# A change to a kernel

A Trainium2 kernel in raw Bass. Each change is traced through the code before it is run; then its result is given, and at the end why.

## The inputs

From the reference program:

~~~python
D_MODEL = 1024
BATCH = 1
SEQ = 256
DEPTH = 2
CTX_LEN = 256
GRID_W = 64
EPS = 1e-6
SSM_WIDTH = 512
SSM_GROUP = 16
SSM_GROUPS = SSM_WIDTH // SSM_GROUP
SSM_STATE = 64
DT_MIN = 0.001
DT_MAX = 0.1
RET_WIDTH = 512
RET_HEADS = 4
RET_HEAD_DIM = RET_WIDTH // RET_HEADS
RET_CHUNK = 128
ROPE_BASE = 10000.0
PEER_HEADS = 8
PEER_NKEYS = 128
PEER_EXPERTS = PEER_NKEYS * PEER_NKEYS
PEER_DKEY = 128
PEER_TOPK = 16
PEER_BLOCK = 128
IN_COLS = SSM_WIDTH + 4 * RET_WIDTH + 2 * D_MODEL
IN_SPLITS = (SSM_WIDTH, SSM_WIDTH + RET_WIDTH, SSM_WIDTH + 2 * RET_WIDTH,
             SSM_WIDTH + 3 * RET_WIDTH, SSM_WIDTH + 4 * RET_WIDTH,
             SSM_WIDTH + 4 * RET_WIDTH + D_MODEL)
kernel_name = "hybrid_s5_retention_peer_diffusion_trunk"
~~~

The reference program's inputs, by name, type and shape:

~~~text
x: float32 [1, 256, 1024]
c: float32 [1, 1024]
ctx: float32 [1, 256, 1024]
c_ctx: float32 [1024]
w_mod: float32 [2, 1024, 6144]
b_mod: float32 [2, 6144]
norm1_g: float32 [2, 1024]
norm2_g: float32 [2, 1024]
w_in: float32 [2, 1024, 4608]
ssm_B_re: float32 [2, 32, 64, 16]
ssm_B_im: float32 [2, 32, 64, 16]
ssm_C_re: float32 [2, 32, 16, 64]
ssm_C_im: float32 [2, 32, 16, 64]
ssm_D: float32 [2, 512]
ssm_lam_re_f: float32 [2, 32, 64]
ssm_lam_im_f: float32 [2, 32, 64]
ssm_log_dt_f: float32 [2, 32]
ssm_lam_re_b: float32 [2, 32, 64]
ssm_lam_im_b: float32 [2, 32, 64]
ssm_log_dt_b: float32 [2, 32]
w_ssm_glu: float32 [2, 512, 2048]
ret_decay_f: float32 [2, 4]
ret_decay_b: float32 [2, 4]
w_ret_up: float32 [2, 512, 1024]
w_out: float32 [2, 1024, 1024]
peer_w_q: float32 [2, 1024, 1024]
peer_sub_keys: float32 [2, 8, 2, 128, 64]
peer_u: float32 [2, 16384, 1024]
peer_v: float32 [2, 16384, 1024]
final_norm_g: float32 [1024]
~~~

## The kernel

This version passes the check below. Parts that the changes do not touch are left out, as marked.

~~~python
import math
from contextlib import ExitStack
import concourse.bass as bass
import numpy as np
from concourse import mybir
P = 128
DM = 1024
KD = DM // P
CTX, SEQ = 256, 256
TL = CTX + SEQ
DEPTH = 2
SSM = 512
# ... lines 13 to 15 left out
GRID_W = 64
EPS = 1e-6
NH, NK, TOPK = 8, 128, 16
# ... lines 19 to 25 left out
MOD_UNITS = 24
# ... lines 27 to 39 left out
C_SEL = 658
C_POW, C_DIAG = 660, 677
C_PAIR = 693
C_N = 757
# ... lines 44 to 47 left out
N_N = 376
# ... lines 49 to 64 left out
MOD_PARTS = {("route", 0, 1): (0, 2), ("route", 0, 0): (2, 5), ("route", 1, 1): (5, 6)}
MOD_W = MOD_UNITS // 6
def next_mod(stage):
    return list(MOD_PARTS).index(stage) if stage in MOD_PARTS else None
def mod_units(stage):
    s0, s1 = MOD_PARTS.get(stage, (0, 0))
    return MOD_W * (s1 - s0)
EARLY, LATE = 2 * MOD_UNITS // 6, 3 * MOD_UNITS // 6
# ... lines 73 to 96 left out
    for st in STAGES:
# ... lines 98 to 128 left out
        self.eng, self.sem, self.n, self.extra = eng, sem, 0, None
# ... lines 130 to 142 left out
def build_program(nc, a, until=None):
    stages = STAGES if until is None else STAGES[:until]
    ctx = ExitStack()
    with ctx:
        def sb(name, shape, dt=F32, on=ctx):
            return on.enter_context(nc.sbuf_tensor(name, shape, dt))
        def sem(name):
            return ctx.enter_context(nc.semaphore(name))
        lend = ExitStack()
        xT = sb("xT", [P, KD, TL], on=lend)
# ... lines 153 to 160 left out
        cst = sb("cst", [P, C_N])
        par = sb("par", [P, N_N])
        s5p = sb("s5p", [P, 6, LANES])
        lg = sb("lg", [P, DEPTH * 2 * RH])
        modT = sb("modT", [P, DEPTH, 6, KD, 2])
# ... lines 166 to 173 left out
        cond0 = sb("cond0", [P, KD, 32], on=lend)
        lend.close()
        dsk = sb("dsk", [P, 2 * DEPTH * S5_ITER, 16], on=mix)
        mcol = sb("mcol", [P, 48], on=mix)
        lend = ExitStack()
        hT = sb("hT", [P, KD, TL], on=lend)
# ... lines 180 to 208 left out
        mrow0 = sb("mrow0", [P, 2 * DM], on=sub)
# ... lines 210 to 215 left out
        rs1 = sb("rs1", [P, TL], on=sub)
# ... lines 217 to 269 left out
        first = ExitStack()
# ... lines 271 to 277 left out
        first = ExitStack()
        h2b = sb("h2b", [P, KD, 2, 192], F32R, on=first)
        idxB = sb("idxB", [P, 3, 192], on=first)
        actB = sb("actB", [P, 2, 192], on=first)
        wB = sb("wB", [P, 2, 384], F32R, on=first)
        whB, wlB = wB[:, :, 0:192], wB[:, :, 192:384]
        first.close()
        sb("first_space", [P, KD * 2 * DENSE + 3 * DENSE], on=peer)
        h2n = sb("h2n", [P, DM], on=peer)
# ... lines 287 to 294 left out
        h2x = sb("h2x", [P, DM], on=over)
# ... lines 296 to 304 left out
        gbuf = sb("gbuf", [P, 2, 2 * DM], on=over)
        yg = sb("yg", [P, DM], on=over)
        last_ = ExitStack()
        gateA = sb("gateA", [P, DENSE // 8, NEAR, 8], on=last_)
        gbufX = sb("gbufX", [P, 2 * DM], on=last_)
# ... lines 310 to 316 left out
        mrow1 = sb("mrow1", [P, 6 * DM], on=over)
# ... lines 318 to 339 left out
        yout = sb("yout", [P, 3, DM], on=over)
        sq3 = sb("sq3", [P, KD, 256], on=over)
        over.close()
        over = ExitStack()
        fout = sb("fout", [P, KD, 256], on=over)
# ... lines 345 to 351 stand in the diff
        mcst_in = sem("mcst_in")
        x_held = sem("x_held")
        x_low_back, x_half_back, x_back = sem("x_low_back"), sem("x_half_back"), sem("x_back")
# ... lines 355 to 357 left out
        cond_zero, cond_ready, mod_row, mod_col, mod_done = sem("cond_zero"), sem("cond_ready"), sem("mod_row"), sem("mod_col"), sem("mod_done")
# ... lines 359 to 369 left out
        h_scaled = sem("h_scaled")
# ... lines 371 to 404 left out
        ident = cst[:, C_ID:C_ID + P]
        hL = pj[:, 0:KD, 0:CTX]
        iota = cst[:, C_IOTA:C_IOTA + P]
        eps = cst[:, C_EPS:C_EPS + 1]
        def sp_(k):
            return s5p[:, k, :] if k < 6 else s5w[:, k - 6, :]
        def bc_part(l, i, n, s=slice(0, P)):
            if l:
                return xT[:, 4 * (i % 2) + n // 2, (n % 2) * P + s.start:(n % 2) * P + s.stop]
# ... lines 414 to 426 left out
        def unit_used(eng, u, i=None, per=0):
            n = u // RING + 1
            eng.wait_ge(used[u % RING], n if i is None else i * (per // RING) + n)
        def slot(u, k, n):
            return ring[:, u % RING, 0:k * n].rearrange("p (k n) -> p k n", n=n)
        CREDIT = {s.name: n for s, n in ((mod_row, 4), (gate_ready, 4), (gate_ps, 4), (w_ready, 2))}
        def count(eng, s, n):
            eng.wait_ge(s, n + CREDIT[s.name])
        def scaled(l, k, s):
            return (hs1 if l else xT)[:, k, s]
# ... lines 437 to 455 left out
            per = 8 * gathers(l) // (NK // RING)
            eng.wait_ge(gather_in[n % 2], i * per + 16 * ((gathers_before(l) + n) // 2 + 1))
# ... lines 458 to 466 stand in the diff
                    if n >= 1:
                        sp.wait_ge(used[u % RING], n)
                else:
                    sp.wait_ge(used[u % RING], i * (per // RING) + n)
                w = src.shape[-1]
                sp.dma_start(ring[:, u % RING, 0:w], src).then_inc(unit_in[u % RING], 16)
            def stream(u, src, count):
                head = RING if u < RING else 0
                for k in range(head):
                    load(u + k, src[k])
                turns_ = (count - head) // RING
                with sp.Fori(0, turns_) as i:
                    for k in range(RING):
                        load(u + head + k, src[bass.ds(i * RING + (head + k), 1)].rearrange("o p n -> (o p) n"), i, RING)
            def load_in(l, k, i=None):
                e, n = BASE[("experts", l, 0)] + k, units_before(("experts", l, 0)) + k - RING
                if i is not None:
                    sp.wait_ge(a_ready, i * RING + (n + 1))
                    src = a["experts"][l, bass.ds(i * RING + k, 1)].rearrange("o p n -> (o p) n")
                else:
                    if k >= RING:
                        sp.wait_ge(a_ready, n + 1)
                    else:
                        sp.wait_ge(used[e % RING], e // RING)
                    src = a["experts"][l, k]
                sp.dma_start(ring[:, e % RING, 0:DM], src[:, 0:DM]).then_inc(u_in[e % RING], 16)
            def load_out(l, k, i=None):
                e = BASE[("experts", l, 0)] + k
                sp.wait_ge(used[e % RING], e // RING if i is None else i + e // RING)
                src = a["experts"][l, k] if i is None else a["experts"][l, bass.ds(i * RING + k, 1)].rearrange("o p n -> (o p) n")
                sp.dma_start(ring[:, e % RING, DM:2 * DM], src[:, DM:2 * DM]).then_inc(unit_in[e % RING], 16)
# ... lines 498 to 502 left out
            def experts_turns(l, first, n):
                with sp.Fori(0, n) as i:
                    for k in range(RING):
                        load_in(l, first + k + 1, i)
                        load_out(l, first + k, i)
# ... lines 508 to 510 left out
                        load_in(l, k + 1)
                    load_out(l, k)
            for st in stages:
# ... lines 514 to 520 stand in the diff
                        if l == 0:
                            for m in (2 * k, 2 * k + 1):
                                load(u + late_at(m), a["w_mod"][0, EARLY + m])
                    sp.wait_ge(h_ready, KD * (norms_before(("norm1", l, 0)) + 1))
                    sp.dma_start(mcst[:, :], a["mixer_consts"]).then_inc(mcst_in, 16)
                    if l:
                        for i in range(2):
                            sp.dma_start(xT[:, 4 * i:4 * i + 4, 0:CTX], a["s5_bc"][l, i].rearrange("p (a b) -> p a b", b=CTX)
                                         ).then_inc(bc_in[i], 16)
                elif kind == "s5":
                    def taps(i):
                        n = 4 * l + i
                        sp.wait_ge(k_copied, n + 1)
                        scratch = a["k_scratch"][n]
                        sp.dma_start(scratch, kbar[:, :, :]).then_inc(k_out, 16)
                        sp.wait_ge(k_out, 16 * (n + 1))
                        for b in range(T8):
                            src = scratch.rearrange("(j r) g x -> r g j x", j=4)[0:16, :, :, 16 * b:16 * b + P]
                            dst = mk[16 * b:16 * b + 16, :, :].rearrange("p (g j) x -> p g j x", g=2)
                            sp.dma_start(dst, src).then_inc(m_in, 16)
                    if l:
                        for k in range(4):
                            load(u + k, a["w_side"][l, k])
                        for i in range(S5_ITER):
                            taps(i)
                            if i + 2 < S5_ITER:
                                sp.wait_ge(k_ps, i + 1)
                                sp.dma_start(xT[:, 4 * (i % 2):4 * (i % 2) + 4, 0:CTX],
                                             a["s5_bc"][l, i + 2].rearrange("p (a b) -> p a b", b=CTX)).then_inc(bc_in[i % 2], 16)
                            for k in range(3 * i + 4, min(3 * i + 7, 3 * S5_ITER)):
                                load(u + k, a["w_side"][l, k])
                    else:
                        load(u, a["s5_bc"][l, 0])
                        for k in range(3):
                            load(u + 1 + k, a["w_side"][l, k])
                        load(u + 4, a["s5_bc"][l, 1])
                        taps(0)
                    for i in range(1, S5_ITER if l == 0 else 1):
                        load(u + 4 * i + 1, a["w_side"][l, 3 * i])
                        load(u + 4 * i + 2, a["w_side"][l, 3 * i + 1])
                        if i + 1 < S5_ITER:
                            load(u + 4 * i + 4, a["s5_bc"][l, i + 1])
                        taps(i)
                        load(u + 4 * i + 3, a["w_side"][l, 3 * i + 2])
                elif kind == "ret":
                    load(u, a["dist"])
                elif kind == "merge":
                    stream(u, a["w_merge"][l], MERGE_UNITS)
                    stream(u + MERGE_UNITS, a["w_out"][l], OUT_UNITS)
                elif kind == "route":
                    if h == 1:
                        sp.wait_ge(x_ready, X_COUNT[("norm2", l, 1)] - OUT_UNITS + 1)
                        sp.dma_start(keys[:, :, :], a["keys"][l]).then_inc(keys_in, 16)
                    stream(u, a["w_q"][l], WQ_UNITS)
                    half = next_mod(st)
                    if last_mod(st):
                        stream(u + WQ_UNITS, a["w_mod"][0, EARLY + LATE:MOD_UNITS], LAST)
                    if half is not None:
                        s0, s1 = MOD_PARTS[st]
                        stream(u + WQ_UNITS + last_mod(st), a["w_mod"][1, MOD_W * s0:MOD_W * s1], MOD_W * (s1 - s0))
                elif kind == "gates" and l < DEPTH - 1:
                    gb = groups_before(st)
                    sp.wait_ge(gidx_ready, 1)
                    for s in range(SLOTS):
                        to, of = slice(MORE * s, MORE * (s + 1)), slice(NK // SLOTS * s, NK // SLOTS * (s + 1))
                        sp.dma_start(gidx2[to, :], placei[P - MORE:P, 0, of]).then_inc(more_in, 16)
                        sp.dma_start(gval2[to, :], pick[P - MORE:P, 0, 2, of]).then_inc(more_in, 16)
# ... lines 588 to 593 left out
                elif kind == "experts" and l < DEPTH - 1:
                    back = a["gate_scratch"].rearrange("m p n t -> p m n t")
                    load_in(l, RING)
                    for b in range(NEAR // BACK):
                        experts_turns(l, RING + BACK * b, BACK // RING)
                        s_ = slice(BACK * b, BACK * (b + 1))
                        for parity in range(2):
                            sp.wait_ge(spill_out[parity], 8 * spills_before(st))
                        count(sp, w_ready, units_before(st) + BACK * (b + 1))
                        sp.dma_start(gateA[:, :, s_, :], back[:, :, s_, :]).then_inc(gate_back, 16)
# ... lines 604 to 610 left out
                elif kind == "final":
                    sp.wait_ge(fin_ready, KD)
                    sp.dma_start(a["out"], fout[:, :, :]).then_inc(stored, 16)
                    sp.wait_ge(stored, 16)
        @block.gpsimd
        def _(pool):
            def gather(l, k):
                at = NK - gathers(l) + k
                pool.indirect_dma_start(gbuf[:, k % 2, :], None, a[f"expert_rows{l}"],
                                        bass.IndirectOffsetOnAxis(gidx[:, at:at + 1], 0)).then_inc(gather_in[k % 2], 16)
            for st in stages:
                kind, l, h = st
                if kind == "route":
# ... lines 624 to 629 left out
                    if p + 1 == routes_by(l):
                        pool.wait_ge(h_ready, KD * (norms_before(("norm2", l, h)) + 1))
                        kept = slice(CTX if l else 0, TL)
                        pool.dma_start(a["x_scratch"][:, :, kept], xT[:, :, kept]).then_inc(x_held, 16)
                elif kind == "gates":
                    gb, first = groups_before(st), NK - gathers(l)
                    idxT = peer_tiles(l)[1]
                    pool.wait_ge(gidx_ready, l + 1)
                    if l == DEPTH - 1:
                        for t_ in (gidx, gval):
                            pool.dma_start(t_[0:HALF, first:NK], t_[HALF:P, 0:NK - first]).then_inc(shift_in, 16)
# ... lines 641 to 645 left out
                    for n in range(dense_tokens(l) // 4):
                        k = 4 * n + 3
                        count(pool, gate_ps, gb + n - 3)
                        pool.tensor_scalar(hot[:, n % 4, 1, 3, :], iota, idxT[:, 1, k:k + 1], idxT[:, 2, k:k + 1],
                                           ALU.is_equal, ALU.mult).then_inc(hot_pool, 1)
                elif kind == "experts":
# ... lines 652 to 664 left out
                    lo_, up_ = slice(0, KD // 2), slice(KD // 2, KD)
                    mine, other = slice(CTX, TL), slice(0, CTX)
                    pool.wait_ge(a_ready, units_before(st) + NK)
                    pool.dma_start(xT[:, lo_, :], a["x_scratch"][:, lo_, :]).then_inc(x_low_back, 16)
                    pool.wait_ge(y_ready, l + 1)
                    pool.dma_start(xT[:, up_, mine], a["x_scratch"][:, up_, mine]).then_inc(x_half_back, 16)
                    pool.dma_start(xT[:, up_, other], a["x_scratch"][:, up_, other]).then_inc(x_back, 16)
# ... lines 672 to 675 left out
                                       ALU.add).then_inc(h_rebuilt, 1)
                elif kind == "ret" and l == 0:
                    pool.wait_ge(proj_out, 18)
# ... lines 679 to 685 stand in the diff
                n = norms_before(st)
                for k in range(KD):
                    pe.wait_ge(sq_ready, KD * n + k + 1)
                    last = mm(ps[:, mean_bank(st), 0:w], cst[:, C_ONES_D:C_ONES_D + P], sqb[:, k, :], k == 0, k == KD - 1)
                last.then_inc(mean_ready, 1)
            def mod_row_of(v, n, bank, cond, i=0):
                arrived(pe, v, i, RING)
                count(pe, mod_row, i * RING + (n - 3))
                w = slot(v, KD, 256)
                for half in range(2):
                    for j in range(4):
                        c = 2 * j + half
                        last = mm(ps[32 * j:32 * j + 32, bank, 0:256], cond[:, c, :], w[:, c, :], half == 0, half == 1)
                last.then_inc(used[v % RING], 1)
            def mod_rows(u, l, first, n, bank, cond):
                with pe.Fori(0, n // RING) as i:
                    for k in range(RING):
                        mod_row_of(u + k, l * MOD_UNITS + first + k, bank + k, cond, i)
            def mod_columns(l, s0, s1, row, bank, begin=0):
                count(pe, mod_row, l * MOD_UNITS + MOD_UNITS // 6 * s1)
                for c in range(s0 * KD, s1 * KD):
                    at = (c - begin * KD) * P
                    last = mm(ps[:, bank, 2 * c:2 * c + 2], row[:, at:at + P], cst[:, C_SEL:C_SEL + 2], True, True)
                last.then_inc(mod_col, 1)
            for st in stages:
# ... lines 711 to 720 stand in the diff
                    if st != ("norm2", 0, 0):
                        norm_mean(st, sq2, 256)
                elif kind == "final":
                    norm_mean(st, sq3, 256)
                elif kind == "front":
                    for k in range(FRONT_UNITS):
# ... lines 727 to 733 left out
                        if k < 4:
                            def token_rows(part, t, c):
                                s = slice(t * P, (t + 1) * P)
                                if k < 2:
                                    x = (hiP if part < 2 else loP)[:, c, s]
                                else:
                                    x = hHi[:, c, s] if part < 2 else low_part(l, c, s)
                                w = (low if part == 1 else high)[:, c * 256:c * 256 + 256]
                                o = ps[:, (0, 1, 6, 7)[t], 0:256] if k == 0 else ps[:, b + t // 2, (t % 2) * 256:(t % 2) * 256 + 256]
                                return mm(o, x, w, part + c == 0, part == 2 and c == KD - 1)
                            if k == 0:
                                for part in range(3):
                                    if part == 1:
                                        pe.wait_ge(fwl_ready, FRONT_UNITS * l + 1)
                                    for c in range(KD):
                                        if part == 0:
                                            pe.wait_ge(h_ready, KD * norms_before(("norm1", l, 0)) + c + 1)
                                        if part == 2:
                                            pe.wait_ge(lo_ready, KD * l + c + 1)
                                        for t in range(TL // P):
                                            last = token_rows(part, t, c)
                            else:
# ... lines 756 to 759 left out
                                for t in range(TL // P):
                                    for part in range(3):
                                        for c in range(KD):
                                            last = token_rows(part, t, c)
                        else:
                            pe.wait_ge(fwl_ready, FRONT_UNITS * l + k + 1)
                            for j in range(2):
                                for c in range(KD):
                                    s_ = slice((j * KD + c) * P, (j * KD + c + 1) * P)
                                    mm(ps[:, b + j, :], high[:, s_], hHi[:, c, :], c == 0, False)
                                    mm(ps[:, b + j, :], low[:, s_], hHi[:, c, :], False, False)
                                    last = mm(ps[:, b + j, :], high[:, s_], low_part(l, c, slice(0, TL)), False, c == KD - 1)
                        last.then_inc(used[f % RING], 1)
                        if l == 0:
                            if k == 1:
                                pe.wait_ge(proj_out, 1)
                            for m in (2 * k, 2 * k + 1):
                                mod_row_of(u + late_at(m), EARLY + m, 4 + m % 4, cond0)
                    if l == 0:
                        mod_columns(0, 2, 5, mrowL, 6, 2)
                elif kind == "s5":
# ... lines 781 to 783 left out
                    def chunks(i):
                        n = 4 * l + i
                        pe.wait_ge(ys_ready, max(n - 1, 0))
                        for g in range(8):
                            for h_ in range(2):
                                rows = unat[:, 8 * i + g, :, :].rearrange("p r c -> p (r c)")
# ... lines 790 to 1014 left out
                elif kind == "route":
# ... lines 1016 to 1057 left out
                    if half is not None:
                        pe.wait_ge(cond_ready, 2 + half)
# ... lines 1060 to 1062 left out
                        s0, s1 = MOD_PARTS[st]
# ... lines 1064 to 1072 left out
                    if not h or l == DEPTH - 1:
                        for c in range(KD):
                            part = h2d[:, c, :] if h else h2T[:, c, P:2 * P]
# ... lines 1076 to 1100 left out
                elif kind == "experts":
# ... lines 1102 to 1114 left out
                    def up(k, i):
                        v = u + k
                        pe.wait_ge(ulo_ready, i * RING + (ub + k + 1))
                        hi, lo_ = ehi[:, k % 2, :], elo[:, v % RING, 0:DM]
                        for c in range(KD):
                            s_ = slice(c * P, (c + 1) * P)
# ... lines 1121 to 1125 left out
                    def down(k, i, end=False):
                        v, last = u + k, None
                        pe.wait_ge(vlo_ready, i * RING + (ub + k + 1))
                        count(pe, w_ready, i * RING + (ub + k + 1))
                        hi, lo_ = ehi[:, 2 + k % 2, :], elo[:, v % RING, DM:2 * DM]
                        for tb in range(1 if l else tiles):
                            t_ = slice(tb * P, min((tb + 1) * P, D))
# ... lines 1133 to 1161 left out
                    if l:
                        pe.wait_ge(y_copied, 5)
                        pair = cst[:, C_PAIR:C_PAIR + 64]
                        for d in range(KD):
                            s_, o = slice(d * P, (d + 1) * P), ps[:, 4 + d // 2, (d % 2) * 256:(d % 2) * 256 + 256]
# ... lines 1167 to 1171 left out
                    else:
                        pe.wait_ge(y_copied, 3)
                        for d in range(KD):
                            s_ = slice(d * P, (d + 1) * P)
                            for q, part in enumerate((yout[:, 2, s_], yg[:, s_], yout[:, 0, s_], yout[:, 1, s_])):
                                last = pe.transpose(ps[:, d, q * P:(q + 1) * P], part, ident)
                            last.then_inc(y_col, 1)
# ... lines 1179 to 1189 stand in the diff
            def stddev(st, rs, w):
                n = norms_before(st)
                act.wait_ge(mean_ready, n + 1)
# ... lines 1193 to 1198 stand in the diff
                        side = hf if w > 256 else lo // CTX
                        s = slice(hf * 256, hf * 256 + 256)
                        d = dst[:, k, s]
# ... lines 1202 to 1205 left out
            def in_order(l):
                for k in range(KD):
                    for side in range(2):
                        s = slice(256 * side, 256 * side + 256)
# ... lines 1210 to 1221 left out
            def filled(cond, n):
                act.wait_ge(cond_zero, n)
                act.activation(cond[:, :, 0:2], par[:, N_C:N_C + 16].rearrange("p (k b) -> p k b", b=2), ACT.Copy
                               ).then_inc(cond_ready, 1)
            def mod_rows(u, row, first, n, bank):
                with act.Fori(0, n // RING) as i:
                    for k in range(RING):
                        unit_used(act, u + k, i, RING)
                        act.activation(row[:, bass.ds(i * (256 * RING) + 256 * (first + k), 256)],
                                       ps[:, bank + k, 0:256], ACT.Copy).then_inc(mod_row, 1)
            def merge_high(l, n):
                v = BASE[("merge", l, 0)] + n
                arrived(act, v)
                if n >= 2:
                    unit_used(act, v - 2)
                w = merge_width(n)
                act.activation(mwH[:, n % 2, 0:w], ring[:, v % RING, 0:w], ACT.Copy).then_inc(mwh_ready, 1)
            for st in stages:
                kind, l, h = st
                u = BASE[st]
# ... lines 1242 to 1248 stand in the diff
                    act.wait_ge(s5_angle, 1)
                    act.activation(sp_(S_R), sp_(S_LR), ACT.Exp)
# ... lines 1251 to 1258 stand in the diff
                        stddev(st, rs1, TL)
                    front_high(l, 0)
# ... lines 1261 to 1263 left out
                elif kind == "norm2" or kind == "final":
                    squares(st, sq2 if kind == "norm2" else sq3, CTX * h, 256)
# ... lines 1266 to 1268 left out
                elif kind == "front":
                    front_high(l, 1)
                    in_order(l)
                    for k in range(FRONT_UNITS):
                        unit_used(act, u + front_at(l, k))
# ... lines 1274 to 1289 left out
                        if l == 0:
                            for m in (2 * k, 2 * k + 1):
                                unit_used(act, u + late_at(m))
                                act.activation(mrowL[:, 256 * m:256 * m + 256], ps[:, 4 + m % 4, 0:256], ACT.Copy
                                               ).then_inc(mod_row, 1)
                        if k + 2 < FRONT_UNITS:
                            front_high(l, k + 2)
                        if k == 0:
                            act.wait_ge(pow_arg, l + 1)
                            own.link(act.activation(pw[:, 0, :, :], phase[:, :, :], ACT.Abs))
                            act.activation(pw[:, 0, :, :], pw[:, 0, :, :], ACT.Sin, scale=-TWO_PI_IN, bias=cst[:, C_HPI:C_HPI + 1])
                            act.activation(pw[:, 1, :, :], phase[:, :, :], ACT.Sin, scale=TWO_PI_IN)
# ... lines 1302 to 1308 stand in the diff
                    w_ = hi - lo
                    def tables(i):
                        n = 4 * l + i
# ... lines 1312 to 1315 left out
                        act.activation(cos, cos, ACT.Sin, scale=-TWO_PI_IN,
                                       bias=cst[:, C_HPI:C_HPI + 1])
# ... lines 1318 to 1324 left out
                    def taps_out(i):
# ... lines 1326 to 1328 left out
                        else:
                            unit_used(act, u + 4 * i)
# ... lines 1331 to 1351 left out
                    def side_out(k, i):
                        unit_used(act, side_at(l, k, i))
# ... lines 1354 to 1457 left out
                elif kind == "route":
                    p = passes_before(st)
                    def scores_out(k, p=p):
                        act.wait_ge(score_out, WQ_UNITS * p + k + 1)
                        b, first = 2 + 2 * (k % 2), 2 * (k == 0)
                        act.activation(sc[:, :, 4 * k + first:4 * k + 4, :].rearrange("p t a n -> p t (a n)"),
                                       ps[:, b:b + 2, P * first:4 * P], ACT.Copy).then_inc(score_ready, 1)
# ... lines 1465 to 1474 left out
                    def queries_out(k, u=u, p=p):
# ... lines 1476 to 1482 left out
                        first = k == 0
                        act.activation(qrT[:, 2 * k + first:2 * k + 2, :],
                                       ps[:, k % 2, 256 * first:512].rearrange("p (a b) -> p a b", b=256), ACT.Copy).then_inc(qr_ready, 1)
# ... lines 1486 to 1493 left out
                    if half is not None:
# ... lines 1495 to 1497 left out
                        s0, s1 = MOD_PARTS[st]
# ... lines 1499 to 1556 left out
                elif kind == "experts":
                    ub = units_before(st)
                    actT = peer_tiles(l)[3]
                    def u_high(k, i):
# ... lines 1561 to 1563 left out
                        act.activation(ehi[:, k % 2, :], ring[:, (u + k) % RING, 0:DM], ACT.Copy).then_inc(uhi_ready, 1)
# ... lines 1565 to 1567 left out
                    if not l:
                        for parity in range(2):
                            act.wait_ge(spill_out[parity], 8 * spills_before(st))
                        act.activation(h2x[:, :], gbufX[:, 0:DM], ACT.Copy).then_inc(more_moved, 1)
# ... lines 1572 to 1574 left out
                    def gathered(n, i):
                        act.wait_ge(dot_ready, i * turn + (gn + n + 1))
                        at, from_ = bass.ds(i * turn + n, 1), bass.ds(i * turn + (n + NK - gathers(l)), 1)
                        own.link(act.activation(ga[:, at], ga[:, at], ACT.Gelu))
                        act.activation(gw[:, at], ga[:, at], ACT.Copy, scale=gval[:, from_]).then_inc(gw_ready, 1)
                    def gathered_more(i):
                        act.wait_ge(more_dot, i + 1)
                        at = bass.ds(i, 1)
                        own.link(act.activation(ga2[:, at], ga2[:, at], ACT.Gelu))
                        act.activation(ga2[:, at], ga2[:, at], ACT.Copy, scale=gval2[:, at]).then_inc(more_gw, 1)
                    def step(k, i, ahead):
                        arrived(act, u + k, i, RING)
                        unit_used(act, u + k - 2, i, RING)
                        act.activation(ehi[:, 2 + k % 2, :], ring[:, (u + k) % RING, DM:2 * DM], ACT.Copy
# ... lines 1589 to 1596 left out
                        count(act, w_ready, i * RING + (ub + k - 1))
# ... lines 1598 to 1609 left out
                        act.activation(yout[:, tb, :], ps[:, 2 * tb:2 * tb + 2, :], ACT.Copy).then_inc(y_copied, 1)
        @block.vector
        def _(dve):
# ... lines 1613 to 1628 stand in the diff
                        d = dst[:, k, s_] if dst is not None else scaled(st[1], k, s_)
                        last = v.scalar_tensor_tensor(d, xT[:, k, lo + hf * 256:lo + hf * 256 + 256],
                                                      gains(k, side), rs[:, s_], ALU.mult, ALU.mult)
                    last.then_inc(done, 1)
            def mod_tables(l, s0, s1, src, n_done):
                dve.wait_ge(mod_col, n_done)
                b = par[:, N_BMOD + 48 * l + KD * s0:N_BMOD + 48 * l + KD * s1].unsqueeze(2).to_broadcast([P, KD * (s1 - s0), 2])
                last = v.tensor_tensor(modT[:, l, s0:s1, :, :].rearrange("p s k c -> p (s k) c"),
                                       src.rearrange("p (a c) -> p a c", c=2), b, ALU.add)
                for n in range(2):
                    if s0 <= 3 * n + 1 < s1:
                        link(last)
                        g = par[:, N_G + 16 * l + 8 * n:N_G + 16 * l + 8 * n + 8].unsqueeze(2).to_broadcast([P, 8, 2])
                        link(v.tensor_scalar(gain[:, l, n, :, :], modT[:, l, 3 * n + 1, :, :], 1.0, None, ALU.add))
                        last = v.tensor_tensor(gain[:, l, n, :, :], gain[:, l, n, :, :], g, ALU.mult)
                last.then_inc(mod_done, 1)
                dve.wait_ge(mod_done, n_done)
# ... lines 1646 to 1657 left out
            for st in stages:
                kind, l, h = st
                u = BASE[st]
                if kind == "mod":
                    v.memset(cond0[:, :, :], 0.0).then_inc(cond_zero, 1)
                    lr, li = par[:, N_LAM:N_LAM + 64], par[:, N_LAM + 64:N_LAM + 128]
# ... lines 1664 to 1668 left out
                    for part in (TP1, TP2, TP3):
                        link(v.scalar_tensor_tensor(sp_(S_TH), sp_(S_K), -part, sp_(S_TH), ALU.mult, ALU.add))
# ... lines 1671 to 1690 left out
                    link(v.tensor_tensor(sp_(S_T0), sp_(S_T0), sp_(S_T1), ALU.add))
                    link(v.tensor_tensor(sp_(S_BR), sp_(S_T0), sp_(S_T2), ALU.mult))
                    link(v.tensor_tensor(sp_(S_T0), sp_(S_SIN), lr, ALU.mult))
# ... lines 1694 to 1701 stand in the diff
                    for k in range(KD):
                        dve.wait_ge(h_ready, KD * norms_before(st) + k + 1)
                        for side in range(2):
                            s_ = slice(256 * side, 256 * side + 256)
# ... lines 1706 to 1711 left out
                    for k in range(KD):
                        for side in range(2):
                            s_ = slice(256 * side, 256 * side + 256)
# ... lines 1715 to 1717 left out
                elif kind == "norm2":
# ... lines 1719 to 1722 left out
                    t_, w = (slice(0, 192), 192) if l else (slice(0, 256), 256) if h else (slice(256, DENSE), P - MORE)
                    link(v.tensor_copy(h2[:, :, 0, t_], h2T[:, :, 0:w]))
                    v.tensor_tensor(h2[:, :, 1, t_], h2T[:, :, 0:w], h2[:, :, 0, t_].bitcast(F32), ALU.subtract)
                elif kind == "final":
                    normed(st, rs2, 256, fout, CTX, lambda k, s: par[:, N_FG + k:N_FG + k + 1], fin_ready)
                elif kind == "front":
                    lanes = slice(l * NG, (l + 1) * NG)
                    kk = cst[:, C_POW:C_POW + 17].unsqueeze(1).to_broadcast([P, NG, 17])
# ... lines 1731 to 1755 left out
                elif kind == "s5":
# ... lines 1757 to 1791 left out
                    def kernel_out(i):
# ... lines 1793 to 1798 left out
                        for at, k in ((0, 8), (8, 1)):
                            cr, ci = (bc_part(l, i, m).rearrange("p (g c) -> p g c", c=16).unsqueeze(2).to_broadcast([P, 8, k, 16])
                                      for m in (B_CRE, B_CIM))
                            pr, pi = (pw[:, c, 8 * i:8 * i + 8, 8 + at:8 + at + k].unsqueeze(3).to_broadcast([P, 8, k, 16])
                                      for c in range(2))
                            g0, g1 = (kernels[c][:, :, 16 * at:16 * at + 16 * k].rearrange("p g (k c) -> p g k c", c=16) for c in range(2))
# ... lines 1805 to 1812 left out
                            if at:
                                last.then_inc(g_ready, 1)
                            else:
# ... lines 1816 to 1822 stand in the diff
                        n = 4 * l + i
                        rst = scr[:, 2, :].rearrange("p (g c) -> p g c", c=NC)
                        v.memset(rst[:, :, 0:1], 0.0)
# ... lines 1826 to 1849 left out
                        f, b = slice(0, HALF), slice(HALF, P)
# ... lines 1851 to 1879 left out
                elif kind == "ret":
# ... lines 1881 to 1905 left out
                    for hd in range(RH):
                        b = 3 * ((hd + 1) % 2)
                        dve.wait_ge(score_ps, l * RH + hd + 1)
                        if hd == 0:
                            unit_used(dve, u)
                        if hd >= 2:
                            dve.wait_ge(o_ps, l * RH + hd - 1)
                        for g, (bank, which) in enumerate(((0, 1), (1, 0), (2, 0))[:3 if lo == 0 else 2]):
                            last = v.scalar_tensor_tensor(
                                sd[:, hd % 2, 2 * g:2 * g + 2, :].rearrange("p a t -> p (a t)"), ps[:, b + bank, :],
# ... lines 1916 to 1924 left out
                    def gated(half):
                        s_ = slice(2 * half, 2 * half + 2)
# ... lines 1927 to 1932 left out
                    def normal(half):
                        s_ = slice(2 * half, 2 * half + 2)
# ... lines 1935 to 1938 left out
                    def out_low(half):
                        s_ = slice(2 * half, 2 * half + 2)
# ... lines 1941 to 1947 left out
                    inverse(1)
                    out_low(0)
                    normal(1)
# ... lines 1951 to 1957 stand in the diff
                    def m_low(j):
                        dve.wait_ge(mh_ready, KD * l + j + 1)
                        v.tensor_tensor(mL[:, j, 0:w_], mT[:, j, 0:w_], mH[:, j, 0:w_].bitcast(F32), ALU.subtract).then_inc(ml_ready, 1)
                    dve.wait_ge(gates_on, 2 * l + 2)
                    for j in range(MERGE_UNITS):
                        dve.wait_ge(sg_ready, KD * l + j + 1)
                        unit_used(dve, u + j)
# ... lines 1965 to 1974 left out
                    for j in range(OUT_UNITS):
                        unit_used(dve, u + MERGE_UNITS + j)
                        if j + 2 < OUT_UNITS:
                            merge_low(l, MERGE_UNITS + j + 2)
                        for t in range(2):
                            for side in range(lo // CTX, 2):
                                k = 2 * j + t
                                xs = xT[:, k, CTX * side:CTX * side + 256]
# ... lines 1983 to 1986 left out
                elif kind == "route":
# ... lines 1988 to 1991 left out
                    for hd in range(NH + 1):
# ... lines 1993 to 2014 left out
                        if key:
                            one, two = top[:, :, 2 * hd, :], top[:, :, 2 * hd + 1, :]
                            for r0, r1, cols, at in CAND_ROWS:
                                n_, shape = (r1 - r0) * cols, [P, 2, r1 - r0, cols]
                                last = v.tensor_tensor(
                                    cand[:, :, at:at + n_].rearrange("p t (a b) -> p t a b", b=cols),
# ... lines 2021 to 2047 left out
                    dve.wait_ge(nth_ready, l + 1)
                    for k, c in ((TOPK // 2, slice(0, hw)), (TOPK, slice(hw, 2 * hw))):
                        last = v.tensor_tensor(eq[:, :, 0:k, c], rank[:, :, c].unsqueeze(2).to_broadcast([P, 2, k, hw]),
# ... lines 2051 to 2058 stand in the diff
                    v.tensor_tensor(late_, late_, tops.to_broadcast([P, 2 * TOPK, TOPK // 2, 2 * NH]), ALU.mult)
                    for s_ in range(2):
                        early = eq[:, s_, 0:TOPK // 2, 0:hw].rearrange("p k (j m) -> p k j m", j=TOPK // 2)
                        part = tops[:, TOPK * s_:TOPK * s_ + TOPK // 2]
                        last = v.tensor_tensor(early, early, part.to_broadcast([P, TOPK // 2, TOPK // 2, 2 * NH]), ALU.mult)
# ... lines 2064 to 2088 left out
                                                        ALU.mult, ALU.add))
                            v.tensor_copy(placei[:, 0, 0:P], place[:, P:2 * P])
                        v.tensor_copy(gidx[:, :], place[:, 0:P]).then_inc(gidx_ready, 1)
# ... lines 2092 to 2098 stand in the diff
                    dve.wait_ge(pick_col, routes_by(l))
                    dve.wait_ge(x_held, 16 * (l + 1))
                    dve.wait_ge(iota_ready, l + 1)
                    v.memset(zeros[:, :], 0.0).then_inc(zero_ready, 1)
                    row = ps[:, 0, 0:P]
                    for n in range(dense_tokens(l) // 4):
                        g, k = n % 4, 4 * n + 2
                        count(dve, gate_ps, gb + n - 3)
# ... lines 2107 to 2114 left out
                elif kind == "experts":
                    ub = units_before(st)
                    _, _, gate, actT, wh, wl = peer_tiles(l)
                    def u_low(k, i):
                        dve.wait_ge(uhi_ready, i * RING + (ub + k + 1))
                        r = (u + k) % RING
                        v.tensor_tensor(elo[:, r, 0:DM], ring[:, r, 0:DM], ehi[:, k % 2, :].bitcast(F32), ALU.subtract
# ... lines 2122 to 2126 left out
                    if not l:
# ... lines 2128 to 2130 left out
                        v.tensor_tensor(quad[:, :], cst[:, C_PAIR:C_PAIR + MORE], cst[:, C_PAIR + MORE:C_PAIR + 2 * MORE], ALU.add
                                        ).then_inc(quad_ready, 1)
                    def dot_more(j, i):
                        dve.wait_ge(more_rows, i * 16 + 16 * (j + 1))
                        rows = gbufX[:, 0:DM]
                        v.scalar_tensor_tensor(rows, rows, 1.0, h2x[:, :], ALU.mult, ALU.mult, accum_out=ga2[:, bass.ds(i + j, 1)]
                                               ).then_inc(more_dot, 1)
                    def add_more(j, i):
# ... lines 2139 to 2141 left out
                        v.scalar_tensor_tensor(yg2[:, :], gbufX[:, DM:2 * DM], ga2[:, bass.ds(i + j, 1)], yg2[:, :], ALU.mult, ALU.add
                                               ).then_inc(more_acc, 1)
                    def dot(n, i):
                        gather_arrived(dve, l, n, i)
                        at = bass.ds(i * per + n, 1)
                        rows = gbuf[:, n % 2, 0:DM]
                        v.scalar_tensor_tensor(rows, rows, 1.0, h2n[:, :], ALU.mult, ALU.mult, accum_out=ga[:, at]
                                               ).then_inc(dot_ready, 1)
                    def add_row(n, i):
# ... lines 2151 to 2153 left out
                        at = bass.ds(i * per + n, 1)
                        v.scalar_tensor_tensor(yg[:, :], gbuf[:, n % 2, DM:2 * DM], gw[:, at], yg[:, :], ALU.mult, ALU.add
                                               ).then_inc(acc_done, 1)
                    def step(k, i, ahead, first=0):
                        b, k = k % 2, first + k
# ... lines 2159 to 2221 left out
def constants():
# ... lines 2223 to 2248 left out
    for d in range(P):
        at = (t // GRID_W if d < 64 else t % GRID_W).astype(np.float32) * freqs[d % 32]
# ... lines 2251 to 2264 left out
    out["w_mod"] = tiles(f("w_mod"), 1, 256).reshape(L, MOD_UNITS, P, 2048)
# ... lines 2266 to 2326 left out
~~~

## The check

Each version is built for the chip and then run in the instruction-level simulator with its race detector on. The run must end, and the outputs must be finite and agree with the reference within bounds. A version can fail by a data race, a semaphore race, a deadlock, NaN or inf, wrong values, a read of memory that it has not written, or a refusal by the build. The simulator fills memory that was never written with NaN and refuses most reads of bytes that still belong to an earlier tile.

## Change 1, to the kernel above

~~~diff
--- before.py
+++ after.py
@@ -345,7 +345,8 @@
         over.close()
         peer.close()
         ps = ctx.enter_context(nc.psum_tensor("ps", [P, 8, 512], F32))
-        const_in = sem("const_in")
+        cst_in, par_in = sem("cst_in"), sem("par_in")
+        x_in = [sem(f"x_in{k}") for k in range(2)]
         unit_in = [sem(f"unit_in{s}") for s in range(RING)]
         u_in = [sem(f"u_in{s}") for s in range(RING)]
         keys_in = sem("keys_in")
@@ -458,9 +459,8 @@
         block = ctx.enter_context(nc.Block())
         @block.sync
         def _(sp):
-            sp.dma_start(cst[:, :], a["consts"]).then_inc(const_in, 16)
-            sp.dma_start(par[:, :], a["params"]).then_inc(const_in, 16)
-            sp.dma_start(xT[:, :, :], a["x_t"]).then_inc(const_in, 16)
+            sp.dma_start(par[:, :], a["params"]).then_inc(par_in, 16)
+            sp.dma_start(cst[:, :], a["consts"]).then_inc(cst_in, 16)
             def load(u, src, i=None, per=0):
                 n = u // RING
                 if i is None:
@@ -514,7 +514,13 @@
                 kind, l, h = st
                 u = BASE[st]
                 if kind == "mod":
-                    stream(u, a["w_mod"][0, 0:EARLY], EARLY)
+                    for k in range(MOD_W):
+                        load(u + k, a["w_mod"][0, MOD_W + k])
+                    for n in range(2):
+                        part = slice(n * KD // 2, (n + 1) * KD // 2)
+                        sp.dma_start(xT[:, part, :], a["x_t"][:, part, :]).then_inc(x_in[n], 16)
+                    for k in range(MOD_W):
+                        load(u + MOD_W + k, a["w_mod"][0, k])
                 elif kind == "front":
                     for k in range(FRONT_UNITS):
                         load(u + front_at(l, k), a["w_front"][l, k])
@@ -679,7 +685,7 @@
                     pool.dma_start(xT[:, :, :], a["x_t"]).then_inc(x_again, 16)
         @block.tensor
         def _(pe):
-            pe.wait_ge(const_in, 48)
+            pe.wait_ge(cst_in, 16)
             def mm(out, w, x, start, stop, **k):
                 return pe.matmul(out, w, x, start=start, stop=stop, **k)
             def norm_mean(st, sqb, w):
@@ -711,10 +717,19 @@
                 kind, l, h = st
                 u = BASE[st]
                 if kind == "mod":
+                    def part_columns(s, rows, bank):
+                        count(pe, mod_row, rows)
+                        for c in range(s * KD, (s + 1) * KD):
+                            last = mm(ps[:, bank, 2 * c:2 * c + 2], mrow0[:, c * P:c * P + P], cst[:, C_SEL:C_SEL + 2], True, True)
+                        last.then_inc(mod_col, 1)
+                    pe.wait_ge(cond_ready, 1)
+                    for k in range(MOD_W):
+                        mod_row_of(u + k, k, k, cond0)
+                    part_columns(1, MOD_W, 4)
                     norm_mean(("norm1", 0, 0), hT, TL)
-                    pe.wait_ge(cond_ready, 1)
-                    mod_rows(u, 0, 0, EARLY, 0, cond0)
-                    mod_columns(0, 0, 2, mrow0, 4)
+                    for k in range(MOD_W):
+                        mod_row_of(u + MOD_W + k, MOD_W + k, k, cond0)
+                    part_columns(0, 2 * MOD_W, 5)
                 elif kind == "norm1" and l:
                     norm_mean(st, sq1, TL)
                 elif kind == "norm2":
@@ -1179,11 +1194,14 @@
         @block.scalar
         def _(act):
             own = Chain(act, act_own)
-            act.wait_ge(const_in, 48)
+            act.wait_ge(cst_in, 16)
+            act.wait_ge(par_in, 16)
             def squares(st, sqb, lo, w):
                 for k in range(KD):
                     if st != STAGES[1]:
                         act.wait_ge(x_ready, x_for(st, k))
+                    elif k % (KD // 2) == 0:
+                        act.wait_ge(x_in[k // (KD // 2)], 16)
                     if k == KD // 2 and passes_done(st):
                         act.wait_ge(x_back, 16 * passes_done(st))
                     act.activation(sqb[:, k, :], xT[:, k, lo:lo + w], ACT.Square).then_inc(sq_ready, 1)
@@ -1193,6 +1211,8 @@
                 act.activation(rs[:, 0:w], ps[:, mean_bank(st), 0:w], ACT.Sqrt, bias=eps).then_inc(std_ready, 1)
             def shifted(st, dst, w, lo, row):
                 n = norms_before(st)
+                if st == ("norm1", 0, 0):
+                    act.wait_ge(mod_done, 2)
                 for k in range(KD):
                     act.wait_ge(h_scaled, KD * n + k + 1)
                     for hf in range(w // 256):
@@ -1242,7 +1262,6 @@
                 if kind == "mod":
                     own.link(act.activation(par[:, N_C:N_C + 16], par[:, N_C:N_C + 16], ACT.Silu))
                     filled(cond0, 1)
-                    squares(("norm1", 0, 0), hT, 0, TL)
                     own.link(act.activation(lg[:, :], par[:, N_DEC:N_DEC + 16], ACT.Exp))
                     own.link(act.activation(lg[:, :], lg[:, :], ACT.Copy, scale=-1.0))
                     act.activation(sp_(S_DT), par[:, N_LAM + 128:N_LAM + 192], ACT.Exp).then_inc(s5_lam, 1)
@@ -1251,8 +1270,15 @@
                     act.activation(sp_(S_SIN), sp_(S_T1), ACT.Sin)
                     act.activation(sp_(S_COS), sp_(S_T2), ACT.Sin, scale=-1.0,
                                    bias=cst[:, C_HPI:C_HPI + 1]).then_inc(s5_trig, 1)
+                    def rows_of(part, first):
+                        for k in range(MOD_W):
+                            unit_used(act, u + first + k)
+                            at = DM * part + 256 * k
+                            act.activation(mrow0[:, at:at + 256], ps[:, k, 0:256], ACT.Copy).then_inc(mod_row, 1)
+                    rows_of(1, 0)
+                    squares(("norm1", 0, 0), hT, 0, TL)
                     stddev(("norm1", 0, 0), rs1, TL)
-                    mod_rows(u, mrow0, 0, EARLY, 0)
+                    rows_of(0, MOD_W)
                 elif kind == "norm1":
                     if l:
                         squares(st, sq1, 0, TL)
@@ -1302,7 +1328,7 @@
                             act.activation(pmag, pmag, ACT.Exp)
                             act.activation(r8[:, :], s5p[:, S_LR, l * NG:(l + 1) * NG], ACT.Exp, scale=8.0).then_inc(pow_trig, 1)
                     if l == 0:
-                        act.wait_ge(mod_col, 2)
+                        act.wait_ge(mod_col, 3)
                         act.activation(mcol[:, :], ps[:, 6, 2 * 2 * KD:2 * 5 * KD], ACT.Copy).then_inc(mod_out, 1)
                 elif kind == "s5":
                     lo, hi = layer_width(l)
@@ -1613,16 +1639,18 @@
             own = Chain(dve, dve_own)
             link = own.link
             v = nc.vector
-            dve.wait_ge(const_in, 48)
+            dve.wait_ge(cst_in, 16)
+            dve.wait_ge(par_in, 16)
             for s_ in (mod_row, gate_ready, gate_ps, w_ready):
                 dve.sem_inc(s_, CREDIT[s_.name])
             def inverted(st, rs, w):
                 dve.wait_ge(std_ready, norms_before(st) + 1)
                 link(v.reciprocal(rs[:, 0:w], rs[:, 0:w]))
             def normed(st, rs, w, dst, lo, gains, done):
-                if st != ("norm1", 0, 0):
-                    inverted(st, rs, w)
+                inverted(st, rs, w)
                 for k in range(KD):
+                    if st == ("norm1", 0, 0) and k == 3:
+                        mod_tables(0, 0, 1, ps[:, 5, 0:2 * KD], 2)
                     for hf in range(w // 256):
                         side = hf if w > 256 else lo // CTX
                         s_ = slice(hf * 256, hf * 256 + 256)
@@ -1694,8 +1722,7 @@
                     link(v.tensor_tensor(sp_(S_T1), sp_(S_COS), li, ALU.mult))
                     link(v.tensor_tensor(sp_(S_T0), sp_(S_T0), sp_(S_T1), ALU.subtract))
                     link(v.tensor_tensor(sp_(S_BI), sp_(S_T0), sp_(S_T2), ALU.mult))
-                    inverted(("norm1", 0, 0), rs1, TL)
-                    mod_tables(0, 0, 2, ps[:, 4, 0:4 * KD], 1)
+                    mod_tables(0, 1, 2, ps[:, 4, 2 * KD:4 * KD], 1)
                 elif kind == "norm1":
                     normed(st, rs1, TL, None, 0, lambda k, s: gain[:, l, 0, k, s:s + 1], h_scaled)
                     front_low(l, 0)
@@ -1816,7 +1843,7 @@
                                 link(last)
                         dve.wait_ge(g_ready, n + 1)
                     def skips():
-                        dve.wait_ge(mod_col, 2)
+                        dve.wait_ge(mod_col, 3)
                         v.tensor_tensor(dsk[:, :, :], cst[:, C_DIAG:C_DIAG + 16].unsqueeze(1).to_broadcast([P, 16, 16]),
                                         par[:, N_D:N_D + 16].unsqueeze(2).to_broadcast([P, 16, 16]), ALU.mult).then_inc(d_ready, 1)
                     def states(i):
@@ -1951,7 +1978,7 @@
                     out_low(1)
                     if l == 0:
                         dve.wait_ge(mod_out, 1)
-                        mod_tables(0, 2, 5, mcol[:, :], 2)
+                        mod_tables(0, 2, 5, mcol[:, :], 3)
                 elif kind == "merge":
                     lo, hi = layer_width(l)
                     w_ = hi - lo
@@ -2051,8 +2078,8 @@
                                                nth[:, 0:k, c].unsqueeze(1).to_broadcast([P, 2, k, hw]), ALU.is_equal)
                     link(last)
                     if next_route(st):
-                        mod_tables(0, 5, 6, ps[:, 3, 10 * KD:12 * KD], 3)
-                        mod_tables(1, 0, 2, ps[:, 2, 0:4 * KD], 4)
+                        mod_tables(0, 5, 6, ps[:, 3, 10 * KD:12 * KD], 4)
+                        mod_tables(1, 0, 2, ps[:, 2, 0:4 * KD], 5)
                         normed(next_route(st), rs2, 256, h2T, 0, lambda k, s: gain[:, l, 1, k, s:s + 1], h_scaled)
                     tops = topf[:, :, :, :, :].rearrange("p s k t h -> p (s k) (t h)").unsqueeze(2)
                     late_ = eq[:, :, :, hw:2 * hw].rearrange("p s k (j m) -> p (s k) j m", j=TOPK // 2)
@@ -2092,7 +2119,7 @@
                     half = next_mod(st)
                     if half:
                         s0, s1 = MOD_PARTS[st]
-                        mod_tables(1, s0, s1, ps[:, 2, 2 * s0 * KD:2 * s1 * KD], 4 + half)
+                        mod_tables(1, s0, s1, ps[:, 2, 2 * s0 * KD:2 * s1 * KD], 5 + half)
                 elif kind == "gates":
                     gb = groups_before(st)
                     idxT = peer_tiles(l)[1]
~~~

### Trace

1. The hunks, in order.
 - Semaphores: `const_in` becomes `cst_in`, `par_in`, `x_in[0..1]`.
 - SP: `par` and `cst` first; xT later in two halves, between two groups of four `w_mod` units.
 - PE: waits on `cst_in` only. The "mod" stage becomes four rows, `part_columns(1)` in bank 4, `norm_mean`, four rows, `part_columns(0)` in bank 5.
 - ACT: waits on `cst_in` and `par_in`. `squares` waits on `x_in` and moves after `rows_of(1, 0)`. `shifted` waits `mod_done` 2. The front wait on `mod_col` becomes 3.
 - DVE: `inverted` moves into `normed`. `mod_tables` splits into part 1 in "mod" and part 0 at k == 3 of norm1. Later `mod_col` targets rise by one.

2. Loads. `MOD_W = 24 // 6 = 4`, `EARLY = 8`. First trip: unit u+0 takes `a["w_mod"][0, 4]`, the last of that group takes 7. Then xT channels 0..3 and 4..7 are loaded. The second group takes w_mod 0..3 into units u+4..u+7. Eight units are still consumed, so BASE numbering holds. `load` waits on `used` for a reused slot. PE releases those slots after consuming the first group, which needs cond0, arrival and the DVE credit on `mod_row`. The SP queue does not hang there.

3. Does each row land in the right columns? `rows_of(1, 0)` writes `at = 1024 + 256k`: 1024, 1280, 1536, 1792, from banks 0..3. `part_columns(1, 4, 4)` runs c = 8..15 and reads `mrow0[:, 1024:1152]` up to `[1920:2048]`, writing bank 4 columns 16..31. DVE reads `ps[:, 4, 2 * KD:4 * KD]`, which is 16..31. Part 0: `at` = 0..768, c = 0..7, bank 5 columns 0..15, read as `ps[:, 5, 0:2 * KD]`. The bias slice starts at `KD * s0`, so 8 and 0. All agree.

4. Can PE overwrite a bank that ACT still reads? `count(pe, mod_row, n - 3)` carries credit 4. For n = 0 the target is 1, met by the DVE credit. For n = 4 it is 5, so row 0 has been copied out of bank 0. For n = 7 it is 8. `part_columns(1, 4, ...)` has already waited for 8, and `part_columns(0, 8, ...)` waits for 12. These are all four credits plus every required ACT copy, so no partial combination can meet them.

5. xT readers. ACT waits `x_in[0]` at k = 0 and `x_in[1]` at k = 4, each with a single DMA of 16, as the Trainium skill's DMA page asks (only the full 16 means all data landed). DVE never waits on `x_in`. Its first printed xT access is in `normed`, after `inverted`, which waits `std_ready` 1. That increment follows `mean_ready`, which follows all eight squares and both x waits. The in-place write of xT is therefore ordered after the load and the ACT reads.

6. cst and par readers. PE operands shown are `C_ONES_D`, `C_SEL`, `ident` and `C_PAIR`, all in cst. ACT and DVE wait for both arrays. The separate semaphores leave no shared-count ambiguity. Pool reads `iota` in gates, after `gidx_ready` from DVE, which waited for cst.

7. Does the mod stage deadlock? ACT fills cond0 after `cond_zero`, runs the s5 trig after `s5_angle`, then takes rows 0..3. PE needs `cond_ready`, the arrival of the units and the DVE credit on `mod_row` for these. DVE reaches `mod_tables(0, 1, 2, ..., 1)` after the s5 algebra and waits `mod_col` 1, supplied by PE after four copies. ACT squares feed PE's mean, which feeds `stddev`. ACT then waits for PE's second four rows, which follow `norm_mean`. No engine needs a later act of its waiter.

8. Does norm1 hang on the new ACT wait for `mod_done` 2? DVE scales k = 0, 1, 2, then calls `mod_tables(0, 0, 1, ..., 2)`. That waits `mod_col` 2, which needs ACT's `rows_of(0, MOD_W)`. Those copies are in the mod stage, ahead of `shifted`. DVE needs nothing from `shifted` there, so the wait resolves. The scaling of k = 0..2 needs only the part-1 gain, completed before the DVE wait for `mod_done` 1. The shift part modT 0 is read only after `mod_done` 2.

9. Bank 5 and bank 4 against the front stage. `mod_row_of(..., 4 + m % 4, ...)` at k = 0 writes banks 4 and 5. Before them PE executes k == 0 `token_rows`, waiting `h_ready` through c = 7. Since ACT waited `mod_done` 2 before shifting, both DVE reads are finished. The bank hazard closes.

10. Mean bank. The expression of `mean_bank(("norm1", 0, 0))` is left out. PE now writes it after bank 4 columns have been handed to DVE, with no wait for DVE; a value of 4 would collide. Bank 5 would be ordered by `stddev` before `rows_of(0, ...)`. The printed lines do not place it in 4, and banks 0..3 were already excluded by the passing order, where row matmuls followed the mean with no wait on `stddev`. No fault follows from the shown code.

11. Buffer life. cond0 is lent space, 8 × 32 = 256 words, and dsk is 16 × 16 = 256 if `S5_ITER` is 4. `skips` now waits `mod_col` 3, the increment of the front columns, after the last cond0 use. A wait left at 2 would have been early. mrow0 is now written before hT's squares. Whether `sub` shares bytes with hT is left out; no shown line gives an overlap.

12. Numbering of `mod_col` and `mod_done`. New sequence: part 1 = 1, part 0 = 2, front = 3, part 5 of layer 0 = 4, layer 1 parts 0..1 = 5, then `5 + half` gives 6 and 7. `mod_out` handling uses 3. From the front columns on, every printed absolute target moves by one, and each `mod_tables` adds one `mod_done`. Other waits, if any, stand in left-out lines.

13. `inverted` in `normed`. For norm1 of layer 0 it was called in mod and skipped later; now it runs once in `normed`. The reciprocal is linked before rs1 is used. A double inversion does not occur. The change adds three semaphores, out of the 256 on the core, of which some are reserved.

14. Weighing. The riskiest new accesses are DVE's bank 5 read, closed by ACT's `mod_done` 2 wait ahead of `h_ready`, and DVE's unwaited xT read, closed by `std_ready`. The unseen mean bank and the mrow0/hT layout leave residual doubt. The forecast is a pass.

Verdict before the run: it passes the check (chance of passing: 82 in 100).

### Result

The version passed the check. It also gave the right result on a Trainium2 chip.

## Why change 1 passed

A near version failed with a data race:

~~~text
RaceCondition: Single-core race (core 0)
WRITE(modT) without proper synchronization with prior op READ(modT) which is Activation instruction #27, but this WRITE is only synchronized with Activation instructions through #25.
Prior Instruction I-8817 : ACT Activation wait:S[h_scaled]>=1 out=[dt.float32r@hiP_set+384:[[4096, 128], [1, 64], [-128, 4]]] in=[dt.float32@xT_set:[[4096, 128], [1, 256]], dt.float32@modT_set:[[192, 128], [1, 1]], 1, 0] func=ActivationFunctionType.Identity 
[cut]
~~~

From that version to this one:

~~~diff
--- before.py
+++ after.py
@@ -1212,4 +1212,6 @@
             def shifted(st, dst, w, lo, row):
                 n = norms_before(st)
+                if st == ("norm1", 0, 0):
+                    act.wait_ge(mod_done, 2)
                 for k in range(KD):
                     act.wait_ge(h_scaled, KD * n + k + 1)
~~~

DVE now scales channels 0, 1 and 2 of layer 0's norm1 before it computes the shift: `mod_tables(0, 0, 1, ps[:, 5, 0:2 * KD], 2)` runs inside `normed` at `k == 3`. Each scaled channel ends with `.then_inc(done, 1)`, so `h_scaled` reaches 1 before part 0 of `modT` is written. In the near version ACT's `shifted` waits only on `act.wait_ge(h_scaled, KD * n + k + 1)`, a target of 1 for k = 0, and that says nothing about the shift.

The near version lacks `act.wait_ge(mod_done, 2)`. Its message names an ACT Identity activation that waits `h_scaled>=1`, reads `xT` and a one-element-per-partition `modT` operand, and writes `hiP`: the k = 0 shift. The later write of `modT` is synchronized with ACT only through #25, while this read is #27. The writer is not printed; it is likely the `tensor_tensor` in the `k == 3` call. That activation would also use a shift not yet computed.

With the added line ACT starts shifting only after the second `mod_done`, whose increment is attached to the last vector instruction of that same call. DVE's scaling needs nothing from `shifted`, and `rows_of(0, MOD_W)` stands earlier on ACT, so the wait ends. The deciding rule comes from the message and the code: a semaphore orders only what precedes its increment.

The trace in hindsight. The forecast was right. Step 8 decided it: it places the scaling of k = 0..2 ahead of the part 0 table, shows that the `mod_done` 2 wait resolves, and ends with modT 0 read only after it. Step 14 ranks the bank 5 and xT reads as riskiest instead of this one.



Step 2 rests on the unprinted value of RING, step 9 on the unprinted `h_ready` increment, step 10 on `mean_bank`, step 11 on the layout of `sub` and hT and on `S5_ITER`, and step 12 on unseen waits. The pass with the race detector leaves no fault from these for this version in the simulator; the right result on the chip adds one good run, not a proof of order there.

To carry over. When a table's computation is moved into the middle of a producer loop, check whether the semaphore that the consumer waits on per iteration is incremented before the table is written; if so, find a separate wait on the table's own increment ahead of the first read.
